# A change to a kernel

A Trainium2 kernel in raw Bass. Each change is traced through the code before it is run; then its result is given, and at the end why.

## The inputs

From the reference program:

~~~python
D_MODEL = 1024
BATCH = 1
SEQ = 512
DEPTH = 2
DEC_BATCH = 8
DEC_SEQ = 8
PAST_LEN = 4096
PAGE_SIZE = 128
HEAD_DIM = 64
H_A = 8
H_B = 8
H_C = D_MODEL // HEAD_DIM
D_A = H_A * HEAD_DIM
D_B = H_B * HEAD_DIM
D_C = H_C * HEAD_DIM
LORA_W = 64
LORA_A = 64
LORA_G = 128
RW_SPLITS = (D_A, 2 * D_A, 3 * D_A, 3 * D_A + LORA_W, 3 * D_A + LORA_W + LORA_A)
RW_COLS = 3 * D_A + LORA_W + LORA_A + LORA_G
FOX_COLS = 3 * D_B + H_B
EVEN_COLS = RW_COLS + FOX_COLS
ODD_COLS = 3 * D_C
D_FF = 4 * D_MODEL
DIL_PAIRS = ((128, 1), (512, 4), (2048, 16))
MAX_WINDOW = max(w for w, _ in DIL_PAIRS)
Q_BLOCK = 128
ROPE_THETA = 10000.0
NORM_EPS = 1e-6
LNX_EPS = 64e-5
ATTN_SCALE = HEAD_DIM ** -0.5
N_EVEN = (DEPTH + 1) // 2
N_ODD = DEPTH // 2
f32 = jnp.float32
kernel_name = "rwkv7_fox_dilated_hybrid_step"
~~~

The reference program's inputs, by name, type and shape:

~~~text
x_prompt: float32 [1, 512, 1024]
x_sample: float32 [8, 8, 1024]
cache_fox_k: float32 [1, 320, 128, 8, 64]
cache_fox_v: float32 [1, 320, 128, 8, 64]
cache_fox_logf: float32 [1, 320, 128, 8]
state_rwkv_wkv: float32 [1, 8, 8, 64, 64]
state_rwkv_shift: float32 [1, 8, 1792]
state_dil_k: float32 [1, 8, 2048, 16, 64]
state_dil_v: float32 [1, 8, 2048, 16, 64]
page_table: int32 [8, 32]
c_prompt: float32 [1, 1024]
c_sample: float32 [8, 1024]
ada_w: float32 [2, 2, 1024, 3072]
ada_b: float32 [2, 2, 3072]
norm_pre: float32 [2, 2, 1024]
norm_post: float32 [2, 2, 1024]
mlp_up: float32 [2, 1024, 4096]
mlp_down: float32 [2, 4096, 1024]
ev_w_in: float32 [1, 1024, 3336]
ev_w_out: float32 [1, 1024, 1024]
rw_mu: float32 [1, 1792]
rw_w0: float32 [1, 512]
rw_w2: float32 [1, 64, 512]
rw_a0: float32 [1, 512]
rw_a2: float32 [1, 64, 512]
rw_g2: float32 [1, 128, 512]
rw_k_k: float32 [1, 512]
rw_k_a: float32 [1, 512]
rw_r_k: float32 [1, 8, 64]
rw_lnx_w: float32 [1, 512]
rw_lnx_b: float32 [1, 512]
fox_b_f: float32 [1, 8]
od_w_in: float32 [1, 1024, 3072]
od_w_out: float32 [1, 1024, 1024]
~~~

## The kernel

This version passes the check below. Parts that the changes do not touch are left out, as marked.

~~~python
from contextlib import ExitStack
import numpy as np
import concourse.bass as bass
from concourse import mybir
P = 128
D = 1024
KC = D // P
NPR = 512
NSEQ, NNEW = 8, 8
NDEC = NSEQ * NNEW
TOK = NPR + NDEC
HALF = TOK // 2
NTILE = NPR // P
HD = 64
DA = 512
RWC, FXC, ODC = 14, 12, 24
RW_COLS = RWC * P
PAGES, PAGE = 32, 128
FF = 4096
DILT = 10
WIN = 2048
SCALE = HD ** -0.5
NEG = -1e30
NW = 4
# ... lines 25 to 29 left out
F16 = mybir.dt.float16
# ... lines 31 to 36 left out
def shape_constants():
# ... lines 38 to 103 left out
    def pack(d):
        at, n = {}, 0
# ... lines 106 to 109 left out
    pair = {}
# ... lines 111 to 120 left out
    def __init__(self, eng, sem, start=0):
        self.eng, self.sem, self.base, self.n = eng, sem, start, 0
# ... lines 123 to 130 left out
def build_trunk(nc, I, O):
    top = ExitStack()
    count = [0]
    live = []
    def sem(name):
        count[0] += 1
        live.append(nc.alloc_semaphore(name=f"{name}_{count[0]}"))
        return live[-1]
# ... lines 139 to 152 left out
    def sb(scope, name, shape, dt=F32):
        count[0] += 1
        return scope.enter_context(nc.sbuf_tensor(f"{name}_{count[0]}", shape, dt))
    bank = [top.enter_context(nc.psum_tensor(f"bank{i}", [P, 512], F32)) for i in range(8)]
# ... lines 157 to 162 left out
    wring = [sb(top, f"wring{i}", [P, KC, P]) for i in range(NW)]
    cst = sb(top, "cst", [P, width(at_c)])
    C = {k: cst[:, o:o + n] for k, (o, n) in at_c.items()}
    mod = sb(top, "mod", [P, 96, 9])
    vec = sb(top, "vec", [P, 106])
    abT = sb(top, "abT", [P, 96])
    omka = sb(top, "omka", [P, 4])
    std = sb(top, "std", [P, TOK])
    rstd = sb(top, "rstd", [P, TOK])
    scT = sb(top, "scT", [P, KC, 32])
    pt_sb = sb(top, "pt_sb", [1, NSEQ * PAGES], I32)
# ... lines 174 to 181 stand in the diff
    passed = sem("passed")
    def wait_apart(eng, s, value):
        eng.wait_ge(s, value)
        eng.sem_inc(passed, 1)
# ... lines 186 to 216 left out
    def load_weights(eng, k, lo, hi):
        view, _, parts = segs[k]
        def one(i, s):
            u = place(k, s)
            wait_apart(eng, w_free, i * BODY + (u + 1))
            dst = wring[u % NW][:, :, :]
            if k in ADA:
                dst = dst.rearrange("p (a b) n -> p a (b n)", a=2)
# ... lines 225 to 234 left out
    def conditioning(subs, modrow):
# ... lines 236 to 241 left out
        def unit(pe, sub, s, out):
            w = wait_weights(pe, ADA[sub], 0, s).rearrange("p (a b) n -> p a (b n)", a=2)
            for g in range(4):
                a, half = g % 2, g // 2
# ... lines 246 to 286 left out
    def load_and_turn(decay):
        with ExitStack() as sc:
# ... lines 289 to 301 left out
            turned, c_turned, v_turned, vec_out, x_out, sig_ok, silu_ok, sct_ok = (
                sem(n) for n in ("turned", "c_turned", "v_turned", "vec_out", "x_out", "sig_ok", "silu_ok", "sct_ok"))
# ... lines 304 to 306 left out
            def as_rows(name, n):
                a = I[name]
                names = "abcd"[:len(a.shape)]
                return a.rearrange(f"{' '.join(names)} -> ({' '.join(names)})").rearrange("(c p) -> c p", p=P)
            pgc = sb(sc, "pgc", [P, 6 * P])
            pg16 = sb(sc, "pg16", [P, 6 * P], F16)
# ... lines 313 to 320 stand in the diff
                    sp.dma_start(crow[0:1, :], I["c_prompt"]).then_inc(c_in, 16)
                    sp.dma_start(crow[1:9, :], I["c_sample"]).then_inc(c_in, 16)
                    sp.dma_start(cst[:, :], I["cst_common"]).then_inc(cst_in, 16)
                    sp.dma_start(xrow[:, 0:4, :], I["x_prompt"][0].rearrange("(t p) n -> p t n", p=P)).then_inc(x_in, 16)
                    sp.dma_start(xrow[0:NDEC, 4, :], I["x_sample"].rearrange("b t n -> (b t) n")).then_inc(x_in, 16)
                    load_weights(sp, ADA[0], 0, NW)
                    sp.dma_start(pgc[:, :], I["cst_pages"]).then_inc(pg_in, 16)
                    stream(sp, ADA[0])
                @block.tensor
                def _(pe):
# ... lines 331 to 358 left out
                    def turn_pages(g, heads):
# ... lines 360 to 367 left out
                        for h in heads:
                            for b in range(4):
                                rows = slice(32 * b, 32 * b + 32)
                                v = lfp[g][rows, :].rearrange("p (j h) -> p h j", h=8)
                                last = nc.tensor.matmul(bank[b][:, h * 64:(h + 1) * 64], v[:, h, :], C["pages"][rows, :], start=True, stop=True,
                                                        tile_position=(32 * b, 0))
# ... lines 374 to 455 left out
                        cond["copy"](dve, nc.vector.tensor_copy, 0, c)
# ... lines 457 to 481 left out
    def dec(ap):
        return ap.rearrange("p (b t) -> p b t", b=NSEQ)
# ... lines 484 to 495 left out
    def inverse(dve, std_ok, done):
        for h in range(2):
            cols = slice(h * HALF, (h + 1) * HALF)
# ... lines 499 to 508 left out
    def renorm(sub, add, whole=False, root_known=False):
        high, rest = split_views(yT)
# ... lines 511 to 582 left out
    def mixed_split():
        high, rest = split_views(hT)
# ... lines 585 to 597 left out
    def project_gated(k, rhs, sub, before=None, sp_last=None):
# ... lines 599 to 631 left out
    def project_split(k, rhs, copy_act, copy_dve, after_pe=None, after_act=None, after_dve=None, on_pool=None, on_sp=None, act_done=None, single=False, before=None,
                      unrolled=False, sp_last=None, between=None, load=None):
        high, rest = rhs
# ... lines 635 to 760 left out
        project_gated(k, split_views(hT), sub, before=mixed_split(), sp_last=sp_last)
    def scaled_copies(dst, scale=1 / WSCALE):
        return (lambda e, oc, ps: nc.scalar.mul(chunk_at(dst, oc, 0, HALF), ps[:, 0:HALF], scale),
                lambda e, oc, ps: nc.vector.tensor_scalar(chunk_at(dst, oc, HALF, TOK), ps[:, 0:HALF], scale, None, ALU.mult))
    def chunk_at(dst, oc, lo, hi):
        if isinstance(dst, tuple):
            first, last, n = dst
            dst, oc = (first, oc) if oc < n else (last, oc - n)
        return dst[:, ds(oc, 1), lo:hi].rearrange("p a n -> p (a n)")
    def mlp(up, down, sub):
        with ExitStack() as sc:
            uT = sb(sc, "uT", [P, FF // P, TOK])
            high, rest = split_views(uT)
# ... lines 774 to 799 left out
    def turn_rows(jobs, extra=None):
        turned, a_out, d_out = sem("row_turned"), sem("row_a"), sem("row_d")
        groups = []
        for src, c0, n, rows in jobs:
# ... lines 804 to 850 left out
    def attend_prompt(npairs, qT, kT, vrows, chunk0, bias_of, scope, S, PT, late_mask=None, out_room=None, on_sp=None, on_pool=None):
# ... lines 852 to 856 left out
        score_ok, add_ok, max_ok, exp_ok, inv_ok, dg_ok, pt_ok, ptc_ok, sum_ok, o_ok, oc_ok = (
            sem(n) for n in ("score_ok", "add_ok", "max_ok", "exp_ok", "inv_ok", "dg_ok", "pt_ok", "ptc_ok", "sum_ok", "o_ok", "oc_ok"))
        scale_ok = sem("scale_ok")
        scored = lambda U, h: bank[2 * (U % 2) + h]
        turned = lambda v: bank[4 + v % 2]
        mixed, total = bank[6], bank[7]
        with nc.Block() as block:
# ... lines 864 to 950 left out
            def _(act):
# ... lines 952 to 960 left out
                def copy_turned(U):
                    pr, qt = divmod(U, 4)
                    for h in range(2):
                        v = 2 * U + h
                        act.wait_ge(pt_ok, v + 1)
                        if qt == 0 and pr >= 2:
                            act.wait_ge(o_ok, pr - 1)
                        nc.scalar.copy(PT[pr % 2][:, h, qt:4 * qt + 1:3, :],
                                       turned(v)[:, 0:P * (qt + 1)].rearrange("p (t q) -> p t q", q=P)).then_inc(ptc_ok, 1)
# ... lines 970 to 978 left out
            def _(pool):
                for U in range(NU):
                    pr, qt = divmod(U, 4)
# ... lines 982 to 984 left out
                    if qt == 0 and pr:
                        pool.wait_ge(sum_ok, pr)
# ... lines 987 to 993 stand in the diff
        N = NSEQ * nu
        NT_ = NSEQ * nt
        NG = nu // SG
        NP = -(-NG // 2)
        lo_of = lambda p: 2 * SG * p
        hi_of = lambda p: min(2 * SG * (p + 1), nu)
        end_of = lambda p: nu + E if p == NP - 1 else hi_of(p)
# ... lines 1001 to 1015 stand in the diff
            psm = sb(sc, "psm", [P, 2, NP, W])
            csum = sb(sc, "csum", [P, 2, W])
# ... lines 1018 to 1030 stand in the diff
            def v_home(t):
                x = t - LAST
                if VR <= x < VR + KR:
# ... lines 1034 to 1040 left out
            def take_v(eng, t):
                x = t - LAST
                if VR <= x < VR + KR:
                    eng.wait_ge(kt_ok, (NT_ - KR + x - VR + 1) * TU)
                elif x >= VR + KR:
                    eng.wait_ge(v_used, used_up_to(t - VR - KR))
                elif t >= VR:
                    eng.wait_ge(v_used, used_up_to(t - VR))
                dst, landed, _ = v_home(t)
                load_v(eng, t, dst, landed)
            with nc.Block() as block:
                @block.sync
                def _(sp):
                    for t in range(KR, NT_):
                        sp.wait_ge(kt_ok, (t - KR + 1) * TU)
# ... lines 1056 to 1070 left out
                def _(pe):
                    def turn(n):
                        t, part = divmod(n, TU)
# ... lines 1074 to 1102 stand in the diff
                        st, o = ST[s % 2], mixed[s % 2]
                        if u0 % (2 * SG) == 0:
                            pe.wait_ge(exp_ok, s * NP + u0 // (2 * SG) + 1)
                        if u0 == 0:
                            if s >= 2:
                                pe.wait_ge(o_out, (s - 1) * E)
                            else:
                                pe.wait_ge(clear, 2)
                        for u in range(u0, u0 + SG):
                            n = s * nu + u
# ... lines 1113 to 1119 left out
                        last.then_inc(v_used, 1)
                        if u0 + SG == nu:
                            for e in range(E):
                                for j in range(4):
                                    nc.tensor.matmul(o[32 * j:32 * j + 16, 256 * e:256 * e + P], st[:, nu + e, 16 * j:16 * j + 16],
                                                     VNEW[:, 512 * e + j * P:512 * e + (j + 1) * P], start=False, stop=(e == E - 1),
                                                     skip_group_check=E > 1)
# ... lines 1127 to 1132 left out
                            last.then_inc(o_ok, 1)
                    for i in range(slots):
                        if i < N:
                            turn(i)
                        n = i - LAG
                        if 0 <= n < N:
# ... lines 1139 to 1144 stand in the diff
                    pe.wait_ge(o_out, NSEQ * E)
                    for v in range(NSEQ * E):
                        last = nc.tensor.transpose(bank[v // 4][:, (v % 4) * P:(v % 4) * P + P], OD[:, v, :], ident)
# ... lines 1148 to 1167 stand in the diff
                                    exponent(s, p)
                            if r == 2:
                                for p in range(NP // 2, NP):
# ... lines 1171 to 1192 stand in the diff
                    def new_part(s):
                        new = ST[s % 2][:, nu:nu + E, :].rearrange("p e c -> p (e c)")
                        nc.vector.memset(new[NDEC:P, :], NEG).then_inc(clear, 1)
                        dve.wait_ge(new_ok, s + 1)
                        nc.vector.tensor_tensor(new[0:NDEC, :].rearrange("p (h q) -> p h q", q=8), bank[4][0:NDEC, 0:W].rearrange("p (h q) -> p h q", q=8),
                                                new_bias_of(s), ALU.add).then_inc(new_out, 1)
                        dve.wait_ge(pmx_ok, (s + 1) * NP)
                        nc.vector.tensor_reduce(cmx[:, s % 2, :], pmx[:, s % 2, :, :].rearrange("p t c -> p c t"), AX.X, ALU.max).then_inc(cmx_ok, 1)
                        dve.wait_ge(new_out, s + 1)
# ... lines 1202 to 1204 left out
                    def less(s, p):
                        dve.wait_ge(amx_ok, s + 1)
                        v = ST[s % 2][:, lo_of(p):end_of(p), :].rearrange("p (t e) c -> p t (e c)", e=E)
                        nc.vector.tensor_tensor(v, v, amx[:, s % 2, :].unsqueeze(1).to_broadcast([P, (end_of(p) - lo_of(p)) // E, W]),
                                                ALU.subtract).then_inc(sub_ok, 1)
                    def part_sum(s, p):
# ... lines 1211 to 1213 left out
                        nc.vector.tensor_reduce(psm[:, s % 2, p, :].rearrange("p (e c) -> p e c", e=E),
                                                ST[s % 2][:, lo_of(p):end_of(p), :].rearrange("p (t e) c -> p e c t", e=E), AX.X, ALU.add).then_inc(psm_ok, 1)
                        if p == NP - 1:
                            dve.wait_ge(psm_ok, (s + 1) * NP)
                            if s >= 2:
                                dve.wait_ge(o_ok, s - 1)
                            nc.vector.tensor_reduce(csum[:, s % 2, :], psm[:, s % 2, :, :].rearrange("p t c -> p c t"), AX.X, ALU.add).then_inc(csum_ok, 1)
                    def normalise(s):
                        o = mixed[s % 2][:, :].rearrange("p (e c) -> p e c", c=256)
                        dve.wait_ge(o_ok, s + 1)
                        nc.vector.reciprocal(ainv[:, s % 2, :], o[:, 0:E, P]).then_inc(inv_ok, 1)
                        dve.wait_ge(inv_ok, s + 1)
                        for e in range(E):
                            nc.vector.tensor_scalar(OD[:, s * E + e, :], o[:, e, 0:P], ainv[:, s % 2, e:e + 1], None, ALU.mult).then_inc(o_out, 1)
# ... lines 1228 to 1241 stand in the diff
                                    less(s, p)
                            if r == 1:
                                for p in range(NP // 2, NP):
# ... lines 1245 to 1248 left out
                        if n >= 0 and n % nu == nu - 1:
                            normalise(n // nu)
                    dve.wait_ge(back_ok, 1)
                    for vb in range(2 * E):
                        nb = 4 // E
                        for half_ in range(E):
                            for hp in range(2):
                                c, col = chunk0 + 4 * half_, NPR + vb * nb * 8
                                src = bank[vb][64 * hp:64 * hp + 64, :].rearrange("d (b e j r) -> d e j b r", b=nb, e=E, j=4)[:, half_, :, :, 8 * hp:8 * hp + 8]
                                dst = yT[64 * hp:64 * hp + 64, c:c + 4, col:col + nb * 8].rearrange("d j (b q) -> d j b q", b=nb)
# ... lines 1259 to 1286 stand in the diff
            lfrows = sb(outer, "lfrows", [P, 5, 8])
            krows = sb(outer, "krows", [P, 5, 512])
            vT = sb(outer, "vT", [P, 4, TOK])
# ... lines 1290 to 1294 left out
            def load_page(cache):
                src = I[cache][0].rearrange("n p h d -> n p (h d)")
                def load(eng, n, dst, done):
                    for a in range(2):
                        page = eng.value_load(pt_sb[0:1, 2 * n + a:2 * n + a + 1], min_val=0, max_val=319)
                        eng.dma_start(dst[a:P:2, :], src[ds(page, 1), :, :].rearrange("a (p e) n -> (a p) (e n)", e=2)).then_inc(done, 16)
                return load
            load_k, load_v = load_page("cache_fox_k"), load_page("cache_fox_v")
# ... lines 1303 to 1308 left out
            def first_values(pool):
                for t in range(2):
                    load_v(pool, t, V_home[t], v_first[t])
            with ExitStack() as sc:
                qkT = sb(sc, "qkT", [P, 8, TOK])
                vrows = sb(sc, "vrows", [P, 5, 512])
                lf = std[0:8, :]
                t1, t2 = hT[0:8, 0, :], hT[0:8, 1, :]
                ncum = rstd[0:8, 0:NPR]
                minus = flat(hT)[0:8, 2 * TOK:2 * TOK + 8 * P].rearrange("p (h n) -> p h n", h=8)
# ... lines 1319 to 1325 stand in the diff
                        for h in range(2):
                            last = nc.tensor.matmul(bank[4 + h][0:8, 0:HALF], wf[:, k, :], hT[:, k, h * HALF:(h + 1) * HALF],
                                                    start=(k == 0), stop=(k == KC - 1))
                    last.then_inc(f_mm, 1)
                def f_sum(dve, done):
                    dve.wait_ge(f_mm, 1)
                    for h in range(2):
                        nc.vector.tensor_scalar(lf[:, h * HALF:(h + 1) * HALF], bank[4 + h][0:8, 0:HALF], bf_sb[:, 0:1], None, ALU.add).then_inc(z_ok, 1)
# ... lines 1334 to 1344 left out
                def f_scan(dve, done):
                    dve.wait_ge(z_ok, 3)
                    dve.wait_ge(e_ok, 3)
                    nc.vector.tensor_tensor(lf[:, :], t1[:, :], t2[:, :], ALU.subtract).then_inc(f_d, 1)
                    dve.wait_ge(f_d, 1)
                    nc.vector.tensor_tensor_scan(ncum[:, :], C["ones"][0:8, 0:1].to_broadcast([8, NPR]), lf[:, 0:NPR], 0.0, ALU.mult, ALU.add).then_inc(f_d, 1)
# ... lines 1351 to 1383 left out
                def act_extra(act):
                    nc.scalar.copy(split_views(hT)[0], split_views(yT)[0]).then_inc(moved, 1)
                def dve_extra(dve, a_out):
                    nc.vector.tensor_copy(split_views(hT)[1], split_views(yT)[1]).then_inc(moved, 1)
                    dve.wait_ge(a_out, 3)
                    nc.vector.tensor_copy(VNEW[0:NDEC, :], vrows[0:NDEC, 4, :]).then_inc(new_c, 1)
# ... lines 1390 to 1393 left out
                    nc.vector.tensor_tensor(nbias[:, :, :, :].rearrange("p b h q -> p b h q"),
                                            bank[5][0:NDEC, 0:8].unsqueeze(1).unsqueeze(3).to_broadcast([NDEC, NSEQ, 8, 8]),
                                            C["mask_new"][0:NDEC, :].rearrange("p (b q) -> p b q", b=NSEQ).unsqueeze(2).to_broadcast([NDEC, NSEQ, 8, 8]),
                                            ALU.add).then_inc(new_c, 1)
# ... lines 1398 to 1404 left out
                    sp.wait_ge(lt_out, 2)
                    store_tiles(sp, lfrows, O["fox_logf_p"], O["fox_logf_s"])
                turn_rows([(vT, 0, 4, lambda t: vrows[:, t, :]), (qkT, 4, 4, lambda t: krows[:, t, :])], {"pe": pe_extra, "dve": dve_extra, "act": act_extra, "sp": stores})
# ... lines 1408 to 1417 stand in the diff
            p = sb(sc, "p", [P, RWC, TOK])
# ... lines 1419 to 1424 stand in the diff
            early = sc.enter_context(ExitStack())
            later = sb(sc, "later", [P, 2048])
# ... lines 1427 to 1430 left out
            shT = sb(sc, "shT", [P, RWC, NSEQ])
# ... lines 1432 to 1437 left out
            dif, lerp, lst = sem("dif"), sem("lerp"), flat(bonus)[0:9, 0:RW_COLS]
            ends = sb(early, "ends", [P, RWC, 9])
            shrow = e[:, :, :, :].rearrange("p a b c -> p (a b c)")[0:NSEQ, 2 * TOK:2 * TOK + RW_COLS]
            dd = e[:, :, :, :].rearrange("p a b c -> p (a b) c")
            diff = lambda c: (d[:, c, :] if c < 12 else dd[:, c - 12, :])
            st_dif = Steps(nc.vector, dif)
# ... lines 1444 to 1449 stand in the diff
                    last = nc.tensor.transpose(bank[4][:, 8 * c:8 * c + 8], shrow[:, c * P:(c + 1) * P], ident[0:8, 0:8])
                last.then_inc(sh_t, 1)
# ... lines 1452 to 1457 left out
            def mix(dve, c):
# ... lines 1459 to 1467 left out
                nc.vector.scalar_tensor_tensor(pc, dc, vec[:, V_MU + c:V_MU + c + 1], pc, ALU.mult, ALU.add).then_inc(lerp, 1)
# ... lines 1469 to 1486 left out
            def copy_ends(act):
                for g in range(4):
                    n = 512 if g < 3 else 256
                    act.wait_ge(l_t, g + 1)
                    nc.scalar.copy(lst[:, g * 512:g * 512 + n], bank[4 + g][0:9, 0:n]).then_inc(l_o, 1)
# ... lines 1492 to 1498 left out
            halves = [(c, h, slice(h * HALF, (h + 1) * HALF)) for c in range(4) for h in range(2)]
            with nc.Block() as block:
# ... lines 1501 to 1508 left out
                def _(pe):
                    def lora_job(j):
                        kind, c = jobs[j]
                        pe.wait_ge(lo, j + 1)
                        r = slice(0, 64) if kind == 0 else slice(64, 128) if kind == 1 else slice(0, 128)
                        w = (lora, lora, g2)[kind][r, c * P:(c + 1) * P]
                        src = (tw, p[64:128, 12, :], tg)[kind]
# ... lines 1516 to 1521 stand in the diff
                        lora_job(j)
                        if j in group_behind:
                            cond["group"](pe, 1, group_behind[j])
                        if j == 3:
                            pe.wait_ge(kk2, 1)
                            for i, (c, h, cols) in enumerate(halves):
                                if i >= 2:
                                    pe.wait_ge(n1, i - 1)
                                nc.tensor.matmul(bank[6 + h][:, 0:HALF], C["blockones"], e[:, c, 0, cols], start=True, stop=True).then_inc(s1, 1)
# ... lines 1531 to 1537 left out
                    for i, (c, h, cols) in enumerate(halves):
                        if i >= 4:
                            pe.wait_ge(b_o, i - 3)
                        nc.tensor.matmul(bank[i % 4][:, 0:HALF], C["blockones"], bonus[:, c, cols], start=True, stop=True).then_inc(bs, 1)
# ... lines 1542 to 1545 left out
                def _(act):
                    def lora_out(j):
                        kind, c = jobs[j]
                        act.wait_ge(lm, j + 1)
                        for h in range(2):
                            ps, cols = bank[2 * (j % 2) + h][:, 0:HALF], slice(h * HALF, (h + 1) * HALF)
# ... lines 1552 to 1649 left out
            rr, ro, uu, uo, hh, ho, pm_ok, pm_o, e_ok, e_o, s_ok, s_o, y_ok, y_o, c_ok, o_ok = (
# ... lines 1651 to 1655 left out
            with nc.Block() as block:
# ... lines 1657 to 1660 left out
                def _(pe):
# ... lines 1662 to 1669 left out
                    def matrices(t):
                        for half in range(2):
# ... lines 1672 to 1676 left out
                            for pr in (2 * half, 2 * half + 1):
                                for j, v in enumerate((kdT, bdT)):
                                    for q, hp in ((0, 0), (1, 1), (0, 1), (1, 0)):
                                        if q in chunks(t):
                                            at = 256 * (pr % 2) + 128 * j
# ... lines 1682 to 1963 left out
            with nc.Block() as block:
# ... lines 1965 to 1971 left out
                def _(pe):
# ... lines 1973 to 1992 left out
                    for j in range(4):
                        for b in (2 * j, 2 * j + 1):
                            for a in range(4):
                                at = (b % 2) * 256 + a * 64
# ... lines 1997 to 2093 left out
                def _(dve):
# ... lines 2095 to 2098 left out
                    def spread(pr, m):
                        src = row[0:NDEC, 0, :] if m == 0 else nU
# ... lines 2101 to 2171 left out
                    for c in range(4):
                        nc.vector.tensor_scalar(y[:, c, new], y[:, c, new], vec[:, V_LW + c:V_LW + c + 1], vec[:, V_LB + c:V_LB + c + 1],
                                                ALU.mult, ALU.add).then_inc(scaled, 1)
                    dve.wait_ge(scaled, 9)
                    nc.vector.tensor_tensor(y[:, :, new], y[:, :, new], bonus[:, :, new], ALU.add).then_inc(plus, 1)
# ... lines 2177 to 2179 left out
            late.close()
            recycling(project_mixed)(EVOUT, 0, all_stored)
    def dilated():
# ... lines 2183 to 2189 stand in the diff
            K_home = [flat(vT)[:, i * 1024:(i + 1) * 1024] for i in range(4)]
            k_in = [sem(f"k_in{i}") for i in range(4)]
            oc_in = sem("oc_in")
            def load_tile(name):
                src = I[name][0].rearrange("b w h d -> b w (h d)")
                early = src.rearrange("b (g r) n -> b g r n", r=16)
                def load(eng, n, dst, done):
                    seq, tile = divmod(n, DILT)
# ... lines 2198 to 2201 left out
                    eng.dma_start(dst[:, :], a).then_inc(done, 16)
                return load
            load_k, load_v = load_tile("state_dil_k"), load_tile("state_dil_v")
            def first_reads(sp):
                for t in range(4):
                    load_k(sp, t, K_home[t], k_in[t])
                all_stored(sp)
            def load_consts(sp):
                sp.dma_start(odd_consts[:, :], I["cst_odd"]).then_inc(oc_in, 16)
            with ExitStack() as sc:
# ... lines 2212 to 2218 stand in the diff
                        load_weights(sp, k, s, s + 1)
                    load_weights(sp, ODOUT, 0, NW)
# ... lines 2221 to 2256 left out
                def take_keys(dve, done):
                    nc.vector.tensor_copy(KNEW[:, :, :], qkT[:, 8:16, NPR:TOK]).then_inc(nw, 1)
                    nc.vector.memset(VNEW[NDEC:P, :], 0.0).then_inc(nw, 1)
# ... lines 2260 to 2271 left out
                def stores(sp, a_out, d_out):
# ... lines 2273 to 2275 left out
                    store(sp, O["dil_v_s"], VNEW[0:NDEC, :])
# ... lines 2277 to 2280 left out
                turn_rows([(vT, 0, 8, lambda t: vrows[:, t, :] if t < NTILE else VNEW), (qkT, 8, 8, lambda t: krows[:, t, :] if t < NTILE else vrows[:, t, :])],
                          {"pe": lambda pe: cond["turn"](pe, 3), "act": lambda act: None, "dve": lambda dve, a_out: cond["finish"](dve, 3), "sp": stores})
                spare = flat(hT)
# ... lines 2284 to 2291 stand in the diff
        with ExitStack() as sc:
            rows = sb(sc, "orows", [P, 5, D])
            out = O["y_prompt"].rearrange("(t p) n -> p t n", p=P)
            with nc.Block() as block:
                @block.scalar
                def _(act):
                    roots(act, bank[4:6], std1)
                    for c in range(KC):
                        act.wait_ge(turned, c + 1)
                        nc.scalar.copy(rows[:, 0:NTILE, c * P:(c + 1) * P], bank[c % 2][:, :].rearrange("p (t n) -> p t n", t=NTILE)).then_inc(row_a, 1)
                        nc.scalar.copy(rows[0:NDEC, NTILE, c * P:(c + 1) * P], bank[2 + c % 2][0:NDEC, 0:P]).then_inc(smp_a, 1)
# ... lines 2303 to 2318 left out
                def _(sp):
                    for c in range(2, KC + 1, 2):
                        cols = slice((c - 2) * P, c * P)
# ... lines 2322 to 2326 left out
    with top:
        with ExitStack() as even:
            decay = sb(even, "decay", [P, NSEQ, 8, PAGES])
# ... lines 2330 to 2365 left out
~~~

## The check

Each version is built for the chip and then run in the instruction-level simulator with its race detector on. The run must end, and the outputs must be finite and agree with the reference within bounds. A version can fail by a data race, a semaphore race, a deadlock, NaN or inf, wrong values, a read of memory that it has not written, or a refusal by the build. The simulator fills memory that was never written with NaN and refuses most reads of bytes that still belong to an earlier tile. The race detector takes semaphore waits and drains, with what follows from them, as order. Queue order serves between TensorE's matmuls and transposes, except in the row-tile case below; on another engine it does not order a compute instruction's write after an earlier compute instruction's read, whatever the distance. It also counts as data races, when nothing orders them, two engines on one PSUM bank and 32-partition quadrant, reads included; two matmuls from different row tiles of one tiling mode into one bank and quadrant; and two Pool instructions in which different Q7 cores both read or both write the same 16 partitions, the cores being counted from each operand's start partition. A wait on an engine's compute instruction covers its earlier compute instructions. Most reads of SBUF or PSUM bytes last written under another tensor's name are refused, padding included.

## Change 1, to the kernel above

~~~diff
--- before.py
+++ after.py
@@ -174,8 +174,6 @@
     pt_col = sb(top, "pt_col", [P, 2], I32)
     bf_sb = sb(top, "bf_sb", [8, 1])
     wf = sb(top, "wf", [P, KC, 8])
-    lora = sb(top, "lora", [P, DA])
-    g2 = sb(top, "g2", [P, DA])
     ident = C["ident"]
     V_MU, V_W0, V_A0, V_KK, V_KA, V_RK, V_LW, V_LB, V_PRE, V_POST = 0, 14, 18, 22, 26, 30, 34, 38, 42, 74
     eps_rms, one_col, eps_lnx, tiny = (C["small"][:, j:j + 1] for j in range(4))
@@ -313,8 +311,7 @@
             small = [(prow[o:o + n, :], as_rows(name, n)) for name, o, n in rows]
             small += [(abrow[:, :], as_rows("ada_b", 96)), (pt_sb[:, :], I["page_table"].rearrange("(o b) p -> o (b p)", o=1)),
                       (bf_sb[:, :], I["fox_b_f"].rearrange("o h -> h o")),
-                      (wf[:, :, :], I["ev_w_in"][0].rearrange("(k p) n -> p k n", p=P)[:, :, RW_COLS + 1536:RW_COLS + 1544]),
-                      (lora[0:64, :], I["rw_w2"][0]), (lora[64:128, :], I["rw_a2"][0]), (g2[:, :], I["rw_g2"][0])]
+                      (wf[:, :, :], I["ev_w_in"][0].rearrange("(k p) n -> p k n", p=P)[:, :, RW_COLS + 1536:RW_COLS + 1544])]
             with nc.Block() as block:
                 @block.sync
                 def _(sp):
@@ -987,7 +984,6 @@
                     for h in range(2):
                         nc.gpsimd.tensor_scalar(DG[h][:, qt, :], ident, rinv[:, U % SR, h:h + 1], None, ALU.mult).then_inc(dg_ok, 1)
     def attend_past(nt, E, TU, KR, VR, LEAD, chunk0, Q, KNEW, VNEW, load_k, load_v, bias_of, new_bias_of, K_home, k_in, V_home=(), v_first=(), LANDED=16):
-        QB, QH, QL = Q
         SG = 4
         nu = nt * TU
         W = 64 * E
@@ -1001,15 +997,17 @@
         NB = 4
         LAG = 2
         VLAG = nu + LEAD
-        turned = [bank[i] for i in (0, 1, 6)]
+        BACK = LAG + 1
+        turned = [bank[0], bank[1]]
         scored = [bank[2], bank[3]]
+        backed = bank[6]
         mixed = [bank[5], bank[7]]
         NT = len(turned)
         with ExitStack() as sc:
             K = K_home
             V = list(V_home) + [sb(sc, f"vslot{i}", [P, 512 * TU]) for i in range(len(V_home), VR)]
-            KH = [sb(sc, f"KH{i}", [P, 512], F16) for i in range(NB)]
-            KL = [sb(sc, f"KL{i}", [P, 512], F16) for i in range(NB)]
+            KT = [sb(sc, f"KT{i}", [P, 512]) for i in range(NB)]
+            SQ = [sb(sc, f"SQ{i}", [P, 256]) for i in range(2)]
             ST = [sb(sc, f"ST{i}", [P, nu + E, 64]) for i in range(2)]
             pmx = sb(sc, "pmx", [P, 2, NP, W])
             cmx, amx = (sb(sc, n, [P, 2, W]) for n in ("cmx", "amx"))
@@ -1018,13 +1016,19 @@
             ainv = sb(sc, "ainv", [P, 2, E])
             OD = sb(sc, "OD", [P, NSEQ * E, P])
             v_in = list(v_first) + [sem(f"v_in{i}") for i in range(len(v_first), VR)]
-            kt_ok, hi_out, lo_out, sc_ok, sc_out, new_ok, new_out, v_used, o_ok, o_out = (
-                sem(n) for n in ("kt_ok", "hi_out", "lo_out", "sc_ok", "sc_out", "new_ok", "new_out", "v_used", "o_ok", "o_out"))
+            kt_ok, kt_a, kt_d, sc_ok, sq_out, bk_ok, sc_out, new_ok, new_out, v_used, o_ok, o_out = (
+                sem(n) for n in ("kt_ok", "kt_a", "kt_d", "sc_ok", "sq_out", "bk_ok", "sc_out", "new_ok", "new_out", "v_used", "o_ok", "o_out"))
             pmx_ok, cmx_ok, amx_ok, sub_ok, exp_ok, psm_ok, csum_ok, inv_ok, clear, back_ok, back_out = (
                 sem(n) for n in ("pmx_ok", "cmx_ok", "amx_ok", "sub_ok", "exp_ok", "psm_ok", "csum_ok", "inv_ok", "clear", "back_ok", "back_out"))
             slots = N + VLAG
             LAST = NT_ - nt
             assert NT_ % KR == 0 and nt >= VR
+            by_dve = lambda n: n % NB == 1
+            def wait_copied(eng, n):
+                if by_dve(n):
+                    eng.wait_ge(kt_d, n // NB + 1)
+                else:
+                    eng.wait_ge(kt_a, n // NB * (NB - 1) + max(n % NB, 1))
             def used_up_to(t):
                 return ((t + 1) * TU + SG - 1) // SG
             late = {x: sem(f"v_late{x}") for x in range(VR + KR, nt) if x % 2 == 1}
@@ -1074,29 +1078,36 @@
                         b = turned[n % NT]
                         pe.wait_ge(k_in[t % KR], LANDED * (t // KR + 1))
                         if n >= NT:
-                            pe.wait_ge(lo_out, n - NT + 1)
+                            wait_copied(pe, n - NT)
                         for j in range(4):
                             last = nc.tensor.transpose(b[:, j * P:(j + 1) * P], K[t % KR][:, 512 * part + j * P:512 * part + (j + 1) * P], ident)
                         last.then_inc(kt_ok, 1)
                     def products(n):
-                        v, i, g = n // nu * E + n % E, n % NB, n // SG
-                        pe.wait_ge(lo_out, n + 1)
+                        i, g, pair, even = n % NB, n // SG, n % SG // 2, n % 2 == 0
+                        wait_copied(pe, n)
                         if n % SG == 0 and g >= 2:
-                            pe.wait_ge(sc_out, g - 1)
+                            pe.wait_ge(sq_out, g - 1)
                         for j in range(4):
-                            o = scored[g % 2][:, (n % SG) * 64 + 16 * j:(n % SG) * 64 + 16 * j + 16]
-                            jc = slice(j * P, (j + 1) * P)
-                            nc.tensor.matmul(o, KH[i][:, jc], QH[:, v, j, :], start=True, stop=False)
-                            nc.tensor.matmul(o, KH[i][:, jc], QL[:, v, j, :], start=False, stop=False)
-                            last = nc.tensor.matmul(o, KL[i][:, jc], QH[:, v, j, :], start=False, stop=True)
+                            last = nc.tensor.matmul(scored[g % 2][32 * j:32 * j + 32, pair * P:(pair + 1) * P], Q[:, n // nu * 2 + n % 2, j, :],
+                                                    KT[i][:, j * P:(j + 1) * P], start=even, stop=not even, tile_position=(0, 32 * j),
+                                                    skip_group_check=True)
                         last.then_inc(sc_ok, 1)
+                    def turn_back(g):
+                        pe.wait_ge(sq_out, g + 1)
+                        if g:
+                            pe.wait_ge(sc_out, 2 * g)
+                        for pair in range(2):
+                            cols = slice(pair * P, (pair + 1) * P)
+                            last = nc.tensor.transpose(backed[:, cols], SQ[g % 2][:, cols], ident)
+                        last.then_inc(bk_ok, 1)
                     def new_scores(s):
                         if s:
                             pe.wait_ge(new_out, s)
                         for e in range(E):
                             for j in range(4):
-                                last = nc.tensor.matmul(bank[4][0:NDEC, 64 * e + 16 * j:64 * e + 16 * j + 16], KNEW[:, j + 4 * e, :],
-                                                        QB[:, s * E + e, j, :], start=True, stop=True)
+                                last = nc.tensor.matmul(bank[4][0:NDEC, 64 * e + 16 * j:64 * e + 16 * j + 16].rearrange("p (h q) -> p h q", h=2),
+                                                        KNEW[:, j + 4 * e, :], Q[:, s * 2 + e, j, :].rearrange("p (h b q) -> p h b q", h=2, b=2)[:, :, e, :],
+                                                        start=True, stop=True)
                         last.then_inc(new_ok, 1)
                     def values(m):
                         s, u0 = divmod(m * SG, nu)
@@ -1139,6 +1150,9 @@
                             products(n)
                             if n % nu == nu - 1:
                                 new_scores(n // nu)
+                        n = i - BACK
+                        if 0 <= n < N and n % SG == SG - 1:
+                            turn_back(n // SG)
                         n = i - VLAG
                         if n >= 0 and n % SG == SG - 1:
                             values(n // SG)
@@ -1148,20 +1162,28 @@
                     last.then_inc(back_ok, 1)
                 @block.scalar
                 def _(act):
-                    def high(n):
+                    def take_turned(n):
                         i = n % NB
                         act.wait_ge(kt_ok, n + 1)
                         if n >= NB:
                             act.wait_ge(sc_ok, n - NB + 1)
-                        nc.scalar.copy(KH[i][:, :], turned[n % NT][:, :]).then_inc(hi_out, 1)
+                        nc.scalar.copy(KT[i][:, :], turned[n % NT][:, :]).then_inc(kt_a, 1)
+                    def take_scores(g):
+                        act.wait_ge(sc_ok, (g + 1) * SG)
+                        if g >= 2:
+                            act.wait_ge(bk_ok, g - 1)
+                        nc.scalar.copy(SQ[g % 2][:, :], scored[g % 2][:, 0:256]).then_inc(sq_out, 1)
                     def exponent(s, p):
                         st = ST[s % 2]
                         act.wait_ge(sub_ok, s * NP + p + 1)
                         nc.scalar.activation(st[:, lo_of(p):end_of(p), :], st[:, lo_of(p):end_of(p), :], ACT.Exp).then_inc(exp_ok, 1)
                     for i in range(slots):
-                        if i < N:
-                            high(i)
-                        s, r = divmod(i - LAG - nu, nu)
+                        if i < N and not by_dve(i):
+                            take_turned(i)
+                        n = i - LAG
+                        if 0 <= n < N and n % SG == SG - 1:
+                            take_scores(n // SG)
+                        s, r = divmod(i - BACK - nu, nu)
                         if 0 <= s < NSEQ:
                             if r == 1:
                                 for p in range(NP // 2):
@@ -1171,22 +1193,25 @@
                                     exponent(s, p)
                 @block.vector
                 def _(dve):
-                    def low(n):
+                    def take_turned(n):
                         i = n % NB
-                        dve.wait_ge(hi_out, n + 1)
-                        nc.vector.tensor_tensor(KL[i][:, :], turned[n % NT][:, :], KH[i][:, :], ALU.subtract).then_inc(lo_out, 1)
+                        dve.wait_ge(kt_ok, n + 1)
+                        if n >= NB:
+                            dve.wait_ge(sc_ok, n - NB + 1)
+                        nc.vector.tensor_copy(KT[i][:, :], turned[n % NT][:, :]).then_inc(kt_d, 1)
                     def half(g):
                         s, gs = divmod(g, NG)
                         if gs == 0 and s >= 2:
                             dve.wait_ge(o_ok, s - 1)
-                        dve.wait_ge(sc_ok, (g + 1) * SG)
+                        dve.wait_ge(bk_ok, g + 1)
                         u0 = gs * SG
-                        view = lambda x: x.rearrange("p (t h q) -> p t h q", t=SG // E, q=8)
-                        nc.vector.tensor_tensor(view(ST[s % 2][:, u0:u0 + SG, :].rearrange("p t c -> p (t c)")), view(scored[g % 2][:, 0:64 * SG]),
-                                                bias_of(s, u0 // E, SG // E), ALU.add).then_inc(sc_out, 1)
+                        for b in range(2):
+                            nc.vector.tensor_tensor(ST[s % 2][:, u0 + b:u0 + SG:2, :].rearrange("p a (h q) -> p a h q", q=8),
+                                                    backed[:, 0:256].rearrange("p (a h b q) -> p a h b q", a=2, b=2, q=8)[:, :, :, b, :],
+                                                    bias_of(s, u0, b), ALU.add).then_inc(sc_out, 1)
                         if gs % 2 == 1 or gs == NG - 1:
                             p = gs // 2
-                            dve.wait_ge(sc_out, g + 1)
+                            dve.wait_ge(sc_out, 2 * g + 2)
                             nc.vector.tensor_reduce(pmx[:, s % 2, p, :].rearrange("p (e c) -> p e c", e=E),
                                                     ST[s % 2][:, lo_of(p):hi_of(p), :].rearrange("p (t e) c -> p e c t", e=E),
                                                     AX.X, ALU.max).then_inc(pmx_ok, 1)
@@ -1228,14 +1253,14 @@
                     for o in mixed:
                         nc.vector.memset(o[:, :], 1.0).then_inc(clear, 1)
                     for i in range(slots + 1):
-                        if i < N:
-                            low(i)
-                        n = i - LAG
+                        if i < N and by_dve(i):
+                            take_turned(i)
+                        n = i - BACK
                         if 0 <= n < N and n % SG == SG - 1:
                             half(n // SG)
                             if n % nu == nu - 1:
                                 new_part(n // nu)
-                        s, r = divmod(i - LAG - nu, nu)
+                        s, r = divmod(i - BACK - nu, nu)
                         if 0 <= s < NSEQ:
                             if r == 0:
                                 for p in range(NP // 2):
@@ -1259,28 +1284,22 @@
                                 nc.vector.tensor_copy(dst, src).then_inc(back_out, 1)
                     dve.wait_ge(back_out, 4 * E * E)
     def query_steps(Q, src, halves):
-        dst, high, rest = Q
-        zero, qb_ok = sem("zero"), sem("qb_ok")
+        zero, q_ok = sem("zero"), sem("q_ok")
         def on_dve(dve):
-            n = 0
-            nc.vector.memset(dst[:, :, :, :], 0.0).then_inc(zero, 1)
+            nc.vector.memset(Q[:, :, :, :], 0.0).then_inc(zero, 1)
             dve.wait_ge(zero, 1)
-            for half in range(halves):
+            for b in range(2):
                 for j in range(4):
                     for hp in range(2):
                         r = slice(64 * hp, 64 * hp + 64)
-                        n += 1
-                        nc.vector.tensor_scalar(dst[r, half::halves, j, 8 * hp:8 * hp + 8], dec(src[r, 4 * half + j, NPR:TOK]), SCALE, None,
-                                                ALU.mult).then_inc(qb_ok, 1)
-            dve.wait_ge(qb_ok, n)
-            nc.vector.tensor_copy(high[:, :, :, :], dst[:, :, :, :]).then_inc(qb_ok, 1)
-            dve.wait_ge(qb_ok, n + 1)
-            nc.vector.tensor_tensor(rest[:, :, :, :], dst[:, :, :, :], high[:, :, :, :], ALU.subtract).then_inc(qb_ok, 1)
-            dve.wait_ge(qb_ok, n + 2)
+                        at = 16 * hp + 8 * b
+                        nc.vector.tensor_scalar(Q[r, b::2, j, at:at + 8], dec(src[r, (4 * b if halves == 2 else 0) + j, NPR:TOK]), SCALE, None,
+                                                ALU.mult).then_inc(q_ok, 1)
+            dve.wait_ge(q_ok, 16)
         return on_dve
     def fox(decay):
         with ExitStack() as outer:
-            QB, QH, QL = [sb(outer, n, [P, NSEQ, 4, 16], dt) for n, dt in (("QB", F32), ("QH", F16), ("QL", F16))]
+            Q = sb(outer, "Q", [P, 2 * NSEQ, 4, 32])
             KNEW = sb(outer, "KNEW", [P, 4, NDEC])
             VNEW = sb(outer, "VNEW", [P, 512])
             nbias = sb(outer, "nbias", [NDEC, NSEQ, 8, 8])
@@ -1319,7 +1338,7 @@
                 NB = sb(sc, "NB", [P, 8, NPR])
                 f_mm, z_ok, e_ok, f_d, nb_mm, nb_out, knew = (sem(n) for n in ("f_mm", "z_ok", "e_ok", "f_d", "nb_mm", "nb_out", "knew"))
                 first = renorm(0, False, whole=True, root_known=True)
-                steps = query_steps((QB, QH, QL), qkT, 1)
+                steps = query_steps(Q, qkT, 1)
                 def f_pe(pe, act_out, dve_out):
                     first["whole"](pe)
                     for k in range(KC):
@@ -1408,10 +1427,9 @@
                 attend_prompt(4, qkT[:, 0:4, :], qkT[:, 4:8, :], vrows, 4, lambda h, n: NB[:, h, 0:n], sc,
                               [sb(sc, f"S{i}", [P, 2, NPR]) for i in range(3)], [sb(sc, f"PT{i}", [P, 2, 13, P]) for i in range(2)], C["causal"],
                               on_sp=first_reads, on_pool=first_values)
-            def bias_of(vs, t0, n):
-                v = decay[:, vs, :, t0:t0 + n].rearrange("p h t -> p t h")
-                return v.unsqueeze(3).to_broadcast([P, n, 8, 8])
-            attend_past(PAGES // 2, 1, 2, 4, 8, 2, 4, (QB, QH, QL), KNEW, VNEW, load_k, load_v, bias_of,
+            def bias_of(vs, u0, b):
+                return decay[:, vs, :, u0 + b:u0 + 4:2].rearrange("p h a -> p a h").unsqueeze(3).to_broadcast([P, 2, 8, 8])
+            attend_past(PAGES // 2, 1, 2, 4, 8, 2, 4, Q, KNEW, VNEW, load_k, load_v, bias_of,
                         lambda s: nbias[:, s, :, :], K_home, k_in, V_home, v_first, LANDED=32)
     def rwkv():
         with ExitStack() as sc:
@@ -1419,6 +1437,9 @@
             d = sb(sc, "d", [P, 12, TOK])
             e = sb(sc, "e", [P, 4, 2, TOK])
             bonus = sb(sc, "bonus", [P, 4, TOK])
+            lora = sb(sc, "lora", [P, DA])
+            g2 = sb(sc, "g2", [P, DA])
+            lora_in = sem("lora_in")
             rc = sb(sc, "rc", [P, width(at_rw)])
             R = {k: rc[:, o:o + n] for k, (o, n) in at_rw.items()}
             S = [sb(sc, f"S{i}", [P, 4, 64]) for i in range(2)]
@@ -1444,6 +1465,9 @@
             def read_shift(sp):
                 sp.dma_start(shrow, I["state_rwkv_shift"][0]).then_inc(sh_in, 16)
                 sp.dma_start(rc[:, :], I["cst_rwkv"]).then_inc(rc_in, 16)
+                sp.dma_start(lora[0:64, :], I["rw_w2"][0]).then_inc(lora_in, 16)
+                sp.dma_start(lora[64:128, :], I["rw_a2"][0]).then_inc(lora_in, 16)
+                sp.dma_start(g2[:, :], I["rw_g2"][0]).then_inc(lora_in, 16)
             def turn_shift(pe, act_out, dve_out):
                 pe.wait_ge(sh_in, 16)
                 for c in range(RWC):
@@ -1516,6 +1540,7 @@
                         for h in range(2):
                             last = nc.tensor.matmul(bank[2 * (j % 2) + h][:, 0:HALF], w, src[:, h * HALF:(h + 1) * HALF], start=True, stop=True)
                         last.then_inc(lm, 1)
+                    pe.wait_ge(lora_in, 48)
                     pe.wait_ge(th, 2)
                     group_behind = {1: 0, 5: 1, 7: 2, 9: 3, 11: 4}
                     for j in range(12):
@@ -2183,7 +2208,7 @@
         with ExitStack() as outer:
             odd_consts = sb(outer, "odd_consts", [P, width(at_od)])
             R = {k: odd_consts[:, o:o + n] for k, (o, n) in at_od.items()}
-            QB, QH, QL = [sb(outer, n, [P, 2 * NSEQ, 4, 16], dt) for n, dt in (("QBd", F32), ("QHd", F16), ("QLd", F16))]
+            Q = sb(outer, "Qd", [P, 2 * NSEQ, 4, 32])
             KNEW = sb(outer, "KNEWd", [P, 8, NDEC])
             VNEW = sb(outer, "VNEWd", [P, D])
             vT = sb(outer, "vTd", [P, 8, TOK])
@@ -2212,7 +2237,7 @@
                 qkT = sb(sc, "qkTd", [P, 16, TOK])
                 cond = conditioning([3], [flat(hT)[:, 2 * TOK:2 * TOK + 12 * P]])
                 sw_ok, sin_ok, cos_ok, rot, nw = (sem(n) for n in ("sw_ok", "sin_ok", "cos_ok", "rot", "new_rows"))
-                steps = query_steps((QB, QH, QL), qkT, 2)
+                steps = query_steps(Q, qkT, 2)
                 def load_both(sp):
                     rest = sorted([(place(ODIN, s), ODIN, s) for s in range(NW, ODC)] + [(place(ADA[3], s), ADA[3], s) for s in range(24)])
                     for _, k, s in rest:
@@ -2284,8 +2309,8 @@
                 S = [spare[:, 3584:4608].rearrange("p (h n) -> p h n", h=2)] + [sb(sc, f"Sd{i}", [P, 2, NPR]) for i in range(2)]
                 PT = [spare[:, 0:26 * P].rearrange("p (h t q) -> p h t q", h=2, t=13), sb(sc, "PTd", [P, 2, 13, P])]
                 attend_prompt(8, qkT[:, 0:8, :], qkT[:, 8:16, :], vrows, 0, lambda h, n: R["lc_prompt"][:, NPR - n:NPR], sc, S, PT, out_room=all_stored, on_sp=first_reads)
-            attend_past(DILT, 2, 2, 4, 8, 0, 0, (QB, QH, QL), KNEW, VNEW, load_k, load_v,
-                        lambda s, t0, n: R["lc_past"].rearrange("p (t q) -> p t q", t=DILT)[:, t0:t0 + n, :].unsqueeze(2).to_broadcast([P, n, 16, 8]),
+            attend_past(DILT, 2, 2, 4, 8, 0, 0, Q, KNEW, VNEW, load_k, load_v,
+                        lambda s, u0, b: R["lc_past"].rearrange("p (t q) -> p t q", t=DILT)[:, u0 // 2:u0 // 2 + 2, :].unsqueeze(2).to_broadcast([P, 2, 8, 8]),
                         lambda s: R["lc_new"][0:NDEC, 8 * s:8 * s + 8].unsqueeze(1).to_broadcast([NDEC, 16, 8]), K_home, k_in)
     def add_and_store():
         std1, inv1, scaled, added, turned, row_a, smp_a = (sem(n) for n in ("std1", "inv1", "scaled", "added", "turned", "row_a", "smp_a"))
~~~

### Trace

1. The hunks, in order.
- `lora` and `g2` (2 KiB per partition each) leave the top scope. Their three DMAs leave `small`.
- `attend_past` takes a single `Q`. `BACK = LAG + 1 = 3` is new. `turned` shrinks to banks 0 and 1, and bank 6 becomes `backed`.
- `KH`/`KL` (F16) become `KT` (fp32, 4 slots). `SQ` (2 slots) is new.
- Semaphores `hi_out`/`lo_out` become `kt_a`/`kt_d`, with `sq_out` and `bk_ok` added. `by_dve` and `wait_copied` are new.
- PE: `turn` and `products` change, the latter to 32-column tiles. `turn_back` is new, and `new_scores` takes a sliced `Q`. The loop calls `turn_back` at `i - BACK`.
- ACT: `take_turned` and `take_scores` are new, and exponents are placed by `i - BACK - nu`.
- DVE: `take_turned` runs for n % 4 == 1. `half` reads bank 6 in two instructions. `less` and the sums are placed by `i - BACK - nu`.
- `query_steps`, both `Q` tensors, both `bias_of` and both calls change.
- `rwkv` allocates `lora` and `g2`, loads them in `read_shift`, and PE waits `lora_in` 48.

2. Space. Fox `Q`: 2·8·4·32·4 = 8192 B against 2048 + 1024 + 1024 = 4096 B before; this +4096 meets the 4096 B released from the top. Dilated `Q`: 8192 B against 4096 + 2048 + 2048 = 8192 B. `KT` is 4·2048 = 8192 B, and `KH` plus `KL` were 8·1024 = 8192 B. `SQ` adds 2048 B. `rwkv` gets back the 4096 B it lost. Growth is at most 2 KiB, in fox's `attend_past`. The full sum cannot be formed from the printed lines.

3. Are the weights of `lora_job` loaded before use? `lora[0:64]`, `lora[64:128]` and `g2` are written by three DMAs, each adding 16 to `lora_in`. `pe.wait_ge(lora_in, 48)` stands before the first `lora_job`, and 48 needs all three complete. The Trainium skill's DMA page says only the full increment means landed data, and the full sum is what is waited for. Closed.

4. `query_steps`. Over b, j, hp there are 2·4·2 = 16 instructions, and `dve.wait_ge(q_ok, 16)` matches. The write `Q[r, b::2, j, at:at+8]` is [64, 8, 8], as is `dec(...)`. `at` = 16hp + 8b stays within 32. The memset to zero is waited on first. Fox (`halves` 1) uses chunk j for both b; dilated uses 4b + j. Closed.

5. `products`. The stationary operand is `Q[:, n // nu * 2 + n % 2, j, :]`, [128, 32]; moving is [128, 128]; output is partitions 32j..32j+31, column tile 32j. nu is 32 (fox) or 20 (dilated), both even, so n % 2 is the unit parity. n = 0 starts columns 0:128 and n = 1 adds to them. n = 2 starts columns 128:256, clearing the bank's bits in that quadrant, but columns 0:128 are complete by then. Is the sum right? Rows 16hp + 8b + q are nonzero only for parity b, so the two products fill complementary rows. All rows are contracted, so there is one row tile only. Closed.

6. `wait_copied`. The DVE copy of n = 5 is number 2: 5//4 + 1 = 2. ACT copies 0, 2, 3, 4, 6, 7; for n = 4 the formula gives 3 + 1 = 4, for n = 6 it gives 3 + 2 = 5, for n = 7 it gives 6. All match. Slot reuse waits `sc_ok` n − 3, the product of n − 4. Bank reuse in `turn(n)` waits for copy n − 2. Closed.

7. `scored`, `SQ` and `backed`. `products` at g = 2 waits `sq_out` 1, the copy of g = 0. `take_scores(2)` waits `bk_ok` 1, the read of `SQ[0]`. `turn_back(1)` waits `sc_out` 2, both adds of `half(0)`. `half` waits `bk_ok` g + 1, and its reduction waits `sc_out` 2g + 2. The view `(a h b q)` is 2·8·2·8 = 256 columns, and a transposed column is 32j + 16hp + 8b + q, so h = 2j + hp, as `ST` wants. Units u0 + b and u0 + 2 + b match `decay[..., u0 + b:u0 + 4:2]`, and dilated tiles u0//2 and u0//2 + 1. Closed.

8. `new_scores`. The moving view is [P, 2, 8] of slot b = e and the output view is [64, 2, 8]. The parity-e rows of `Q[:, s*2+e]` hold chunk j + 4e queries. Closed.

9. Does moving the exponent by one slot still precede `values`? PE calls `values` when i − `VLAG` is 3 mod 4, with `VLAG = nu + LEAD`, unchanged. ACT now calls `exponent(0, 0)` at i = nu + 3 + 1.
Fox: nu = 32, LEAD = 2, so `VLAG` = 34. The first `values(0)` is at i = 37 and the exponent is at i = 36. `take_turned(36)` needs `kt_ok` 37, which `turn(36)` in PE's trip 36 gives. The fox order holds.

10. Dilated: `attend_past(DILT, 2, 2, 4, 8, 0, 0, ...)`, so nt = 10, E = 2, TU = 2, LEAD = 0. Then nu = 20, N = 160, NG = 5, NP = 3, VLAG = 20.
PE trip 23: `turn(23)` brings `kt_ok` to 24. Next comes `products(21)`. n = 23 − 3 = 20 is no `turn_back`. n = 23 − 20 = 3 gives `values(0)`, with u0 = 0, so `pe.wait_ge(exp_ok, s * NP + u0 // (2 * SG) + 1)` asks `exp_ok` ≥ 1.
ACT trip 23: `take_turned(23)`, no scores (n = 21), and divmod(23 − 3 − 20, 20) = (0, 0), so r = 0 and no exponent.
ACT trip 24: 24 % 4 = 0 is not DVE's, so `take_turned(24)` is issued first, with `act.wait_ge(kt_ok, 25)`. Only after it does r = 1 call `exponent(0, 0)`.
`kt_ok` 25 comes from `turn(24)`, at the head of PE's trip 24, behind the `exp_ok` wait of trip 23.

11. Can another increment free the cycle? `exp_ok` is raised in `exponent` alone, and its first call is on ACT in trip 24. `kt_ok` is raised in `turn` alone, called once per trip. DVE's `less(0, 0)` at trip 23 can fill `sub_ok`, but ACT never reaches the read of it. PE waits for ACT and ACT waits for PE, on every schedule. With the old offset, `exponent(0, 0)` was at i = LAG + nu + 1 = 23, behind `high(23)` needing `kt_ok` 24, which `turn(23)` had already given; so the one-slot delay makes the cycle.

12. Weighing. Counts, layouts and banks in steps 3 to 8 close. The cycle of steps 10 and 11 is certain and follows from printed lines. Nothing ahead of it in fox or rwkv shows a fault. A build refusal over the new operands is the small remaining alternative. The forecast is a deadlock in the dilated `attend_past`: PE in `values(0)` on `exp_ok` ≥ 1 against ACT in `take_turned(24)` on `kt_ok` ≥ 25.

Verdict before the run: it deadlocks (chance of passing: 3 in 100).

### Result

The version deadlocked.

~~~text
DeadlockException: Deadlock detected!
simulate(): machine quiescent with 5 timeline(s) still parked — deadlock:
  Core 0: PE waits for ACT, ACT waits for PE.
  The program has branches, so an instruction said to be still to come may never run.
  Core 0: PE is stuck at I-29506 (EventSemaphore, just before kernel.py:1129): exp_ok_478 (Sem162) is 0 and must be >= 1. ACT I-32302 (Activation, kernel.py:1179) would add 1, but comes 2 instructions after I-32299, where ACT is stuck; 23 more instructions would add to it.
  Core 0: ACT is stuck at I-32299 (EventSemaphore, just before kernel.py:1170): kt_ok_462 (Sem176) is 24 and must be >= 25. PE I-29531 (Matmult, kernel.py:1083) would add 1, but comes 21 instructions after I-29506, where PE is stuck; 135 more instructions would add to it.
  Core 0: DVE is stuck at I-32815 (EventSemaphore, just before kernel.py:1201): kt_ok_462 (Sem176) is 24 and must be >= 26. PE I-29531 (Matmult, kernel.py:1083) would add 1, but comes 21 instructions after I-29506, where PE is stuck; 135 more instructions would add to it.
  Core 0: PL is stuck at I-29066 (DMACopy, kernel.py:2227): v_used_471 (Sem155) is 0 and must be >= 1. PE I-29525 (Matmult, kernel.py:1129) would add 1, but comes 16 instructions after I-29506, where PE is stuck; 39 more instructions would add to it.
  Core 0: SP is stuck at I-28922 (DMACopy, kernel.py:2227): kt_ok_462 (Sem176) is 24 and must be >= 26. PE I-29531 (Matmult, kernel.py:1083) would add 1, but comes 21 instructions after I-29506, where PE is stuck; 135 more instructions would add to it.
~~~

## Trying a fix

Steps 10 and 11 found it: PE in `values(0)` needs `exp_ok` ≥ 1, while ACT needs `kt_ok` ≥ 25 before `exponent(0, 0)`. A repair must put that exponent ahead of `take_turned(24)`; restoring ACT's `LAG` does so and leaves the value ring's timing alone.

~~~diff
--- before.py
+++ after.py
@@ -1184,5 +1184,5 @@
                         if 0 <= n < N and n % SG == SG - 1:
                             take_scores(n // SG)
-                        s, r = divmod(i - BACK - nu, nu)
+                        s, r = divmod(i - LAG - nu, nu)
                         if 0 <= s < NSEQ:
                             if r == 1:
~~~

ACT now issues `exponent(0, 0)` in trip 23, after `take_turned(23)`, whose `kt_ok` 24 precedes PE's wait. DVE issues `less(0, 0)` in its trip 23 and needs nothing later from ACT. Remaining parts meet in trip 24; fox has the same order at 35 and 36. `sub_ok` still guards the data, and space is unchanged. The main risk is a fault in later dilated trips, or wrong values, that the deadlock hid. Chance of passing: 88 in 100.

The patched version passed the check.

The patched version passed the check, so the cycle is gone on that path and no later fault shows; it was not run on a chip. The patch cures the fault. It gives up the slot between `less(0, 0)` and `exponent(0, 0)`: both now stand in trip 23.

"A repair must put that exponent ahead of `take_turned(24)`" is too strong: LEAD = 1 in the dilated call would move `values(0)` to trip 24, behind `turn(24)`.

## Why change 1 failed

Each engine issues in order, so an increment behind a blocked wait cannot arrive, and a cycle of such waits never ends. The rule comes from the code's order and the message. Before the change, no ACT wait ahead of the exponent asked for a turn issued after PE's blocked wait. A chip would hang too; the Trainium skill's page on hangs names unsatisfiable semaphore waits as a cause.

The trace in hindsight. The forecast was right, and by the true cause. Steps 10 and 11 decided it, and they hold.

Step 11's claim that `exp_ok` and `kt_ok` are raised in one place each was made with some lines of the block left out. The message's counts agree: 1 + 23 = 24 exponents, which is 8 · 3, and 24 + 1 + 135 = 160 turns, which is N.

Step 2 could not form the space total. The program was built and run, which settles it. The patched version keeps the layouts, counts and banks of steps 3 to 8, so those closings stand under the checker.

To carry over. When a software-pipelined loop gains a stage that delays one engine's work by a slot, recompute for every caller's parameters the trips in which the consumer waits. Check that no wait the producer meets before its increment, in that trip or an earlier one, needs something the consumer issues after its own wait, whether directly or through another engine.
